# A change to a kernel

A Trainium2 kernel in raw Bass for eight cores. Each change is traced through the code before it is run; then its result is given, and at the end why.

## The inputs

From the reference program:

~~~python
D_MODEL = 1024
BATCH = 16
SEQ = 4096
DEPTH = 2
DEC_BATCH = 8
DEC_SEQ = 64
PAST_LEN = 4096
D_MIX = D_MODEL
POOL_WIDTH = D_MIX // 2
POOL_GROUPS = 4
POOL_GROUP_DIM = POOL_WIDTH // POOL_GROUPS
POOL_WINDOWS = (2, 4, 8, 16)
POOL_KEEP = max(POOL_WINDOWS) - 1
SGU_WIDTH = D_MIX - POOL_WIDTH
SGU_HEADS = 4
SGU_HEAD_DIM = SGU_WIDTH // SGU_HEADS
SGU_CHUNK = 128
D_IN = POOL_WIDTH + 2 * SGU_WIDTH
D_FF = 4 * D_MODEL
N_MOD = 6
EPS = 1e-6
def setup_inputs(seed: int = 0) -> dict:
    key = jax.random.key(seed)
    ks = jax.random.split(key, 20)
    f32 = jnp.float32
    nrm = lambda k, shape: jax.random.normal(k, shape, f32)
    return {
        "x_prompt": nrm(ks[0], (BATCH, SEQ, D_MODEL)),
        "x_sample": nrm(ks[1], (DEC_BATCH, DEC_SEQ, D_MODEL)),
        "state_pool": nrm(ks[2], (DEPTH, DEC_BATCH, POOL_KEEP, POOL_WIDTH)),
        "c_prompt": nrm(ks[3], (BATCH, D_MODEL)),
        "c_sample": nrm(ks[4], (DEC_BATCH, D_MODEL)),
        "w_ada": nrm(ks[5], (DEPTH, D_MODEL, N_MOD * D_MODEL)) * (0.5 * D_MODEL ** -0.5),
        "b_ada": nrm(ks[6], (DEPTH, N_MOD * D_MODEL)) * 0.02,
        "norm_mix_g": 1.0 + 0.05 * nrm(ks[7], (DEPTH, D_MODEL)),
        "w_in": nrm(ks[8], (DEPTH, D_MODEL, D_IN)) * D_MODEL ** -0.5,
        "w_pool": nrm(ks[9], (DEPTH, POOL_GROUPS, POOL_GROUP_DIM, POOL_GROUP_DIM)) * POOL_GROUP_DIM ** -0.5,
        "pool_scale": 1.0 + 0.1 * nrm(ks[10], (DEPTH, POOL_WIDTH)),
        "v_norm_g": 1.0 + 0.05 * nrm(ks[11], (DEPTH, SGU_WIDTH)),
        "v_norm_b": 0.02 * nrm(ks[12], (DEPTH, SGU_WIDTH)),
        "w_spatial": nrm(ks[13], (DEPTH, SGU_HEADS, SGU_CHUNK, SGU_CHUNK)) * SGU_CHUNK ** -0.5,
        "b_spatial": 1.0 + 0.1 * nrm(ks[14], (DEPTH, SGU_HEADS, SGU_CHUNK)),
        "w_out": nrm(ks[15], (DEPTH, D_MIX, D_MODEL)) * D_MIX ** -0.5,
        "norm_ffn_g": 1.0 + 0.05 * nrm(ks[16], (DEPTH, D_MODEL)),
        "w_ff1": nrm(ks[17], (DEPTH, D_MODEL, D_FF)) * D_MODEL ** -0.5,
        "w_ff2": nrm(ks[18], (DEPTH, D_FF, D_MODEL)) * D_FF ** -0.5,
        "final_norm_g": 1.0 + 0.05 * nrm(ks[19], (D_MODEL,)),
    }
~~~

## The kernel

This version passes the check below. Parts that the changes do not touch are left out, as marked.

~~~python
import numpy as np
from contextlib import ExitStack
import concourse.bass as bass
import concourse.mybir as mybir
from concourse.bass_utils import run_bass_kernel_spmd
F32 = mybir.dt.float32
BF16 = mybir.dt.bfloat16
AF = mybir.ActivationFunctionType
ALU = mybir.AluOpType
NCORES = 8
D = 1024
KD = 8
DEPTH = 2
SEQ = 4096
DEC = 64
NTOK = 2 * SEQ + DEC
TILE = 1024
TILEW = TILE + 64
SUB = 512
EPS = 1e-6
RING = 5
NTI = 8
NTL = NTI * DEPTH
# ... lines 24 to 37 left out
class Sub:
    def __init__(self, ti, s):
        self.s = s
        if s == 2:
            self.c0, self.n, self.xj, self.q, self.b = TILE, DEC, 3, None, 2
            self.sample, self.start, self.end, self.g0 = True, False, True, 2 * SEQ
        else:
            self.q = 2 * ti + s
            t0 = (ti % 4) * TILE + s * SUB
            self.c0, self.n, self.xj, self.b = s * SUB, SUB, self.q % 3, ti // 4
            self.sample, self.start, self.end = False, t0 == 0, t0 + SUB == SEQ
            self.g0 = self.b * SEQ + t0
        self.cn = min(128, self.n)
        self.nch = self.n // self.cn
def subs_of(ti):
    return [Sub(ti, s) for s in range(3 if ti == NTI - 1 else 2)]
def norm_order():
    yield (0, 0, 1)
    for i in range(NTL):
        more = (2,) if i // DEPTH == NTI - 1 else ()
        for s in (1,) + more:
            yield (i, s, 1)
        for s in (0, 1) + more:
            yield (i, s, 2)
        if i % 2 == 0:
            if i > 0:
                yield (i - 1, 1, 0)
            yield (i + 1, 0, 1)
        else:
# ... lines 67 to 78 stand in the diff
    dt_in = lambda n, s: nc.dram_tensor(n, s, F32, kind="ExternalInput").ap()
    dt_out = lambda n, s: nc.dram_tensor(n, s, F32, kind="ExternalOutput").ap()
    x_fm = dt_in("x_fm", [128, KD, NTOK])
    smallp_d = dt_in("smallp", [128, NSMALL])
# ... lines 83 to 87 left out
    statein_d = dt_in("statein", [128, DEPTH * 4 * 16])
    w_ada = dt_in("w_ada", [DEPTH, D, 6 * D])
# ... lines 90 to 95 left out
    vout = dt_out("vout", [DEPTH, DEC, 512])
    with ExitStack() as es:
        sb = lambda n, s, d: es.enter_context(nc.sbuf_tensor(n, s, d))
        sem = lambda n: es.enter_context(nc.semaphore(n))
        xs = [sb("xs%d" % j, [128, KD, SUB], F32) for j in range(3)] + [sb("xs3", [128, KD, DEC], F32)]
# ... lines 101 to 132 left out
        statein = sb("statein_sb", [128, DEPTH, 4, 16], F32)
# ... lines 134 to 138 left out
        bsr = [xs[2][:, l, :] for l in range(DEPTH)]
        bank_full = [sem("bank_full%d" % b) for b in range(NBANK)]
        bank_free = [sem("bank_free%d" % b) for b in range(NBANK)]
        ring_full = [sem("ring_full%d" % j) for j in range(RING)]
        x_in = [[sem("x_in%d%d" % (j, k)) for k in range(KD)] for j in range(4)]
        y_out = [[sem("y_out%d%d" % (j, k)) for k in range(KD)] for j in range(4)]
        small_in, state_in, bs_in = sem("small_in"), sem("state_in"), sem("bs_in")
# ... lines 146 to 160 left out
        FREES = []
        def bank(key):
            G[key] = len(G)
            return G[key] % NBANK, G[key] // NBANK
        def full(key):
            return bank_full[G[key] % NBANK], G[key] // NBANK + 1
        def evicted(key):
            return bank_free[G[key] % NBANK], G[key] // NBANK + 1
        def col(c):
            return smallp[:, c:c + 1]
        def sub_no(i, s):
            return 2 * i + s + (1 if i == NTL - 1 else 0)
        def chunks_before(i, s):
            n = 4 * (2 * i + min(s, 2))
            return n + (1 if i == NTL - 1 else 0)
        def tensor_program(e):
            count = {"block": 0, "f1": 0}
            def block_ready(kk):
                i = count["block"]
# ... lines 180 to 187 stand in the diff
                    e.wait_ge(bank_free[b], nb)
                return b
            def spatial_bias(l):
                b = bank_ready(("bt", l))
                for hh in range(4):
                    ins = e.matmul(ps[b][:, hh * 128:(hh + 1) * 128], ones[:, :], WT[:, l * 4 + hh, :], start=True, stop=True)
                ins.then_inc(bank_full[b], 1)
            def ada_block(l, j):
                blk = block_ready(8)
                b = bank_ready(("ada", l, j))
                for m in range(4):
                    for k in range(KD):
                        ins = e.matmul(ps[b][:, m * 3:m * 3 + 3], blk[:, k, m * 128:(m + 1) * 128], scb[:, k, :],
                                       start=k == 0, stop=k == KD - 1)
                ins.then_inc(bank_full[b], 1)
                block_freed(("ada", l, j))
            def stats(i, sub, which):
                n, no = sub.n, NORM_NO[(i, sub.s, which)]
                b = bank_ready(("st", i, sub.s, which))
                for q in range(2):
                    e.wait_ge(sum_step, 3 * (2 * no + q + 1))
                    ins = e.matmul(ps[b][:, :n], ones[:, :], sums[no % 2][q][:, :n], start=q == 0, stop=q == 1)
                ins.then_inc(bank_full[b], 1)
            def pool_in(i, sub, blk):
                for g in range(4):
                    b = bank_ready(("a", i, sub.s, g))
                    for k in range(KD):
                        ins = e.matmul(ps[b][:, :sub.n], blk[:, k, g * 128:(g + 1) * 128], h[:, k, sub.c0:sub.c0 + sub.n],
                                       start=k == 0, stop=k == KD - 1)
                    ins.then_inc(bank_full[b], 1)
# ... lines 218 to 232 left out
            def spatial(i, sub):
                l, cn = i % DEPTH, sub.cn
                e.wait_ge(n_done, chunks_before(i, sub.s) + sub.nch)
                for hh in range(4):
                    b = bank_ready(("sp", i, sub.s, hh))
                    for c in range(sub.nch):
                        ins = e.matmul(ps[b][:, c * cn:(c + 1) * cn], n_t[0:cn, c, hh * 128:(hh + 1) * 128],
                                       WT[0:cn, l * 4 + hh, 0:cn], start=True, stop=True)
                    ins.then_inc(bank_full[b], 1)
            def pool_map(i, sub):
                l, dd = i % DEPTH, (d_t2 if sub.s == 1 else d_t)
                for g in range(4):
                    b = bank_ready(("ya", i, sub.s, g))
                    e.wait_ge(d_done, 4 * sub_no(i, sub.s) + g + 1)
                    e.matmul(ps[b][:, :sub.n], wpool[:, l * 4 + g, :], dd[:, g, :sub.n], start=True,
                             stop=True).then_inc(bank_full[b], 1)
            def out_proj(i, sub, m, blk):
                if m == 0:
                    e.wait_ge(*evicted(("sp", i, sub.s, 3)))
                    e.wait_ge(yb_done, 4 * (sub_no(i, sub.s) + 1))
                    e.wait_ge(*evicted(("ya", i, sub.s, 3)))
                b = bank_ready(("o", i, sub.s, m))
                c = m % 4 * 128
                for k in range(KD):
                    ins = e.matmul(ps[b][:, :sub.n], blk[:, k, c:c + 128], yab[:, k, sub.c0:sub.c0 + sub.n],
                                   start=k == 0, stop=k == KD - 1)
                ins.then_inc(bank_full[b], 1)
# ... lines 260 to 270 left out
            def ff_down(i, half, sub, m, blk):
                if m == 0:
                    e.wait_ge(hid_done, F1_NO[(i, half, sub.s, 15)] + 1)
                b = bank_ready(("f2", i, half, sub.s, m))
                c = m % 2 * 128
                for fc in range(16):
                    ins = e.matmul(ps[b][:, :sub.n], blk[:, fc, c:c + 128], hid[:, fc, sub.c0:sub.c0 + sub.n],
                                   start=fc == 0, stop=fc == 15)
                ins.then_inc(bank_full[b], 1)
            e.wait_ge(ones_done, 1)
            e.wait_ge(scb_done, 1)
            for j in range(4):
                ada_block(0, j)
                if j == 1:
                    stats(0, Sub(0, 0), 1)
            for i in range(NTL):
                ti, l = divmod(i, DEPTH)
                subs = subs_of(ti)
                A, B, C = subs[0], subs[1], (subs[2] if len(subs) > 2 else None)
                late = l == 0 and ti > 0
                bV = block_ready(8)
                for c in range(4):
# ... lines 293 to 300 stand in the diff
                    e.wait_ge(wt_done, 1)
                    for l1 in range(DEPTH):
                        spatial_bias(l1)
                for c in range(4):
                    gate_v(i, B, bV, c)
                if C:
                    stats(i, C, 1)
                spatial(i, A)
                if i == 0:
                    e.wait_ge(wpool_in, 16)
                pool_map(i, A)
                pool_in(i, B, bA)
                gate_u(i, B, bU)
                if C:
# ... lines 315 to 337 stand in the diff
                        stats(i, A, 2)
                if C:
                    for m in range(8):
                        out_proj(i, C, m, bO[m // 4])
                block_freed(("o", i, subs[-1].s, 3))
                block_freed(("o", i, subs[-1].s, 7))
                f1 = []
                for sub in subs:
                    for fc in range(12):
                        if sub is A and fc % 4 == 0:
                            f1.append(block_ready(8))
                        ff_up(i, 0, sub, fc, f1[fc // 4])
                        if sub is A and fc == 2:
                            stats(i, B, 2)
                        if C and sub is B and fc == 1:
# ... lines 353 to 370 stand in the diff
                        for m in range(mb * 2, mb * 2 + 2):
# ... lines 372 to 378 stand in the diff
                    blk = block_ready(8)
                    for sub in subs:
                        for fc in range(fb * 4, fb * 4 + 4):
# ... lines 382 to 388 stand in the diff
                for sub in subs:
                    for m in range(2):
# ... lines 391 to 402 stand in the diff
                        if l == 0:
# ... lines 404 to 417 stand in the diff
                e.preload_act_table_set(name)
            def square(i, sub, which, k):
                n, no = sub.n, count["sq"]
                count["sq"] += 1
                if k % 4 == 0 and no:
                    e.wait_ge(sum_step, 3 * (no // 4))
                if which == 2:
                    e.wait_ge(*evicted(("o", i, sub.s, k)))
                elif which == 1 and i % DEPTH == 0:
                    e.wait_ge(x_in[sub.xj][k], 16 if sub.sample else 16 * (sub.q // 3 + 1))
                else:
                    e.wait_ge(*evicted(("f2", i - which, 1, sub.s, k)))
                e.activation(out=sf[k % 4][:, :n], in_=xs[sub.xj][:, k, :n], func=AF.Square).then_inc(sq_done, 1)
            def root(i, sub, which):
                no, n = NORM_NO[(i, sub.s, which)], sub.n
                if no >= 2:
                    j, s, w = NORM_AT[no - 2]
                    if w:
                        e.wait_ge(nf_done, 8 * (H_NO[(j, s, w)] + 1))
                    else:
                        e.wait_ge(fin_done, 8 * (fin_no(j, s) + 1))
                key = ("st", i, sub.s, which)
                b, r = G[key] % NBANK, rs[no % 2]
                e.wait_ge(*full(key))
                e.activation(out=r[:, :n], in_=ps[b][:, :n], func=AF.Ln, bias=EPS, scale=1.0 / D).then_inc(bank_free[b], 1)
                e.wait_ge(*evicted(key))
                e.activation(out=r[:, :n], in_=r[:, :n], func=AF.Exp, scale=-0.5).then_inc(rs_inv, 1)
            def affine(i, sub, which, k):
# ... lines 446 to 448 left out
                if k == 0:
# ... lines 450 to 455 left out
                    elif i > 0 and not (sub.sample and i == NTL - 2):
# ... lines 457 to 460 left out
            def pool_in(i, sub, g):
                b = G[("a", i, sub.s, g)] % NBANK
                if g == 0:
                    e.wait_ge(halo_in, sub_no(i, sub.s) + 1)
                e.wait_ge(*full(("a", i, sub.s, g)))
                e.activation(out=a_sub[:, g, 16:16 + sub.n], in_=ps[b][:, :sub.n], func=AF.Identity).then_inc(bank_free[b], 1)
# ... lines 467 to 480 left out
            def gate_root(i, sub):
                no = sub_no(i, sub.s)
                e.wait_ge(mv_done, chunks_before(i, sub.s) + sub.nch)
                e.activation(out=sd[0:sub.cn, 0:sub.nch], in_=mv[0:sub.cn, 0:sub.nch, 1], func=AF.Ln, bias=EPS).then_inc(sd_ln, 1)
                e.wait_ge(sd_ln, no + 1)
                e.activation(out=sd[0:sub.cn, 0:sub.nch], in_=sd[0:sub.cn, 0:sub.nch], func=AF.Exp, scale=-0.5).then_inc(sd_inv, 1)
            def pool_map(i, sub):
                l = i % DEPTH
                for g in range(4):
                    b = G[("ya", i, sub.s, g)] % NBANK
                    e.wait_ge(*full(("ya", i, sub.s, g)))
                    e.activation(out=yab[:, g, sub.c0:sub.c0 + sub.n], in_=ps[b][:, :sub.n], func=AF.Identity,
                                 scale=col(C_PSC + l * 4 + g)).then_inc(bank_free[b], 1)
# ... lines 494 to 507 left out
            for k in range(KD):
                square(0, first, 1, k)
            root(0, first, 1)
            for k in range(KD):
                affine(0, first, 1, k)
            for k in range(KD):
                square(0, Sub(0, 1), 1, k)
            for i in range(NTL):
                ti, l = divmod(i, DEPTH)
                subs = subs_of(ti)
                A, B, C = subs[0], subs[1], (subs[2] if len(subs) > 2 else None)
                late = l == 0 and ti > 0
                if late:
                    table("gelu_and_others")
                    for k in range(4):
                        square(i, B, 1, k)
                    gate_v(i, A, 0)
                    gate_v(i, A, 1)
                    for k in range(4, 8):
                        square(i, B, 1, k)
# ... lines 528 to 530 left out
                    root(i, B, 1)
                    affine(i, B, 1, 0)
                    affine(i, B, 1, 1)
                    gate_root(i, A)
                    for g in range(4):
                        pool_in(i, A, g)
# ... lines 537 to 539 left out
                else:
                    root(i, B, 1)
# ... lines 542 to 553 left out
                    pool_in(i, A, 0)
                    affine(i, B, 1, 6)
                    pool_in(i, A, 1)
                    affine(i, B, 1, 7)
                    gate_root(i, A)
                    pool_in(i, A, 2)
                    pool_in(i, A, 3)
                table("gelu_and_others")
                gate_u(i, A)
                if C:
                    for k in range(KD):
                        square(i, C, 1, k)
# ... lines 566 to 577 stand in the diff
                table("gelu_and_others")
                gate_u(i, B)
                if C:
                    gate_v(i, C, 0)
                    for g in range(4):
                        pool_in(i, C, g)
                    gate_u(i, C)
# ... lines 585 to 596 stand in the diff
                    affine(i, A, 2, k)
                for k in range(KD):
                    square(i, B, 2, k)
                for fc in range(12):
                    ff_relu(i, 0, A, fc)
                    if fc == 2:
                        root(i, B, 2)
                    if 3 <= fc < 11:
                        affine(i, B, 2, fc - 3)
                if C:
                    for k in range(KD):
                        square(i, C, 2, k)
                for fc in range(12):
                    ff_relu(i, 0, B, fc)
                    if C and fc == 1:
                        root(i, C, 2)
# ... lines 613 to 617 left out
                for sub in subs:
                    for fc in range(12, 16):
                        ff_relu(i, 0, sub, fc)
                if late:
                    last = Sub(ti - 1, 1)
                    for k in range(KD):
                        square(i - 1, last, 0, k)
                    root(i - 1, last, 0)
                ahead = l == 1 and ti + 1 < NTI
                nxt = Sub(ti + 1, 0) if ahead else None
                for fb in range(4):
                    for sub in subs:
                        for fc in range(fb * 4, fb * 4 + 4):
                            ff_relu(i, 1, sub, fc)
                            if ahead and fb == 0:
                                square(i + 1, nxt, 1, sub.s * 4 + fc)
                            if ahead and fb == 2 and sub is A and fc == 8:
                                root(i + 1, nxt, 1)
                            if ahead and fb == 3 and sub is B:
# ... lines 637 to 640 left out
                if l == 0:
                    for k in range(KD):
                        square(i + 1, A, 1, k)
                    root(i + 1, A, 1)
                    for k in range(KD):
                        affine(i + 1, A, 1, k)
                    for k in range(KD):
                        square(i + 1, B, 1, k)
                else:
                    for k in range(KD):
# ... lines 651 to 661 stand in the diff
                key = ("ada", l, j)
                b = G[key] % NBANK
                e.wait_ge(*full(key))
                c = C_BADA + l * 48 + j * 4
                e.tensor_tensor(out=mod[:, l, j * 4:j * 4 + 4, :], in0=ps[b][:, 0:12].rearrange("p (j b) -> p j b", b=3),
                                in1=smallp[:, c:c + 4].unsqueeze(2).to_broadcast([128, 4, 3]), op=ALU.add).then_inc(bank_free[b], 1)
            def norm_scale(l, which):
                gm, j0, c = (gm1, 8, C_GMIX + l * 8) if which == 1 else (gm2, 32, C_GFFN + l * 8)
                e.wait_ge(*evicted(("ada", l, j0 // 4)))
                e.wait_ge(*evicted(("ada", l, j0 // 4 + 1)))
                e.scalar_tensor_tensor(out=gm[:, l, :, :], in0=mod[:, l, j0:j0 + 8, :], scalar=1.0,
                                       in1=smallp[:, c:c + 8].unsqueeze(2).to_broadcast([128, 8, 3]), op0=ALU.add,
                                       op1=ALU.mult).then_inc(gm_done, 1)
            def sum_up(i, sub, which, k):
                if k % 4 == 0:
                    return
                n, no = sub.n, NORM_NO[(i, sub.s, which)]
                step = 3 * (2 * no + k // 4) + k % 4 - 1
                e.wait_ge(sq_done, 8 * no + k + 1)
                if k % 4 > 1:
                    e.wait_ge(sum_step, step)
                if k % 4 == 3:
                    if no >= 2:
                        j, s, w = NORM_AT[no - 2]
                        e.wait_ge(*full(("st", j, s, w)))
                    out = sums[no % 2][k // 4]
                else:
                    out = sf[0]
                e.tensor_tensor(out=out[:, :n], in0=sf[0][:, :n], in1=sf[k % 4][:, :n], op=ALU.add).then_inc(sum_step, 1)
            def norm_rows(i, sub, which, k):
# ... lines 692 to 696 left out
                e.tensor_tensor(out=nf[f % NNF][:, :n], in0=xs[sub.xj][:, k, :n], in1=rs[no % 2][:, :n],
                                op=ALU.mult).then_inc(nf_done, 1)
            def norm_final(i, sub, k):
                n, no, x = sub.n, NORM_NO[(i, sub.s, 0)], xs[sub.xj]
                e.wait_ge(rs_inv, no + 1)
                e.scalar_tensor_tensor(out=x[:, k, :n], in0=x[:, k, :n], scalar=col(C_GFIN + k), in1=rs[no % 2][:, :n],
                                       op0=ALU.mult, op1=ALU.mult).then_inc(fin_done, 1)
            def halo_before(i, sub):
# ... lines 705 to 708 left out
                if sub.sample:
                    e.wait_ge(state_in, 16)
                    e.tensor_copy(out=a_sub[:, :, 0:16], in_=statein[:, l, :, :]).then_inc(halo_in, 1)
# ... lines 712 to 721 left out
            def pooling(i, sub, g):
# ... lines 723 to 765 left out
            def gate_norm(i, sub):
                l, cn, no = i % DEPTH, sub.cn, sub_no(i, sub.s)
                e.wait_ge(sd_inv, no + 1)
                if sub.s:
                    e.wait_ge(*full(("sp", i, sub.s - 1, 3)))
                for c in range(sub.nch):
                    e.tensor_scalar(n_t[0:cn, c, :], vg[c][0:cn, :], mv[0:cn, c, 0:1], sd[0:cn, c:c + 1], ALU.subtract,
                                    ALU.mult).then_inc(n_done, 1)
# ... lines 774 to 783 left out
            def spatial(i, sub, hh):
                l, n, cn, nch = i % DEPTH, sub.n, sub.cn, sub.nch
# ... lines 786 to 789 left out
                e.wait_ge(*full(("sp", i, sub.s, hh)))
# ... lines 791 to 794 left out
                e.wait_ge(*evicted(("sp", i, sub.s, hh)))
                e.wait_ge(*evicted(("u", i, sub.s, hh)))
                e.tensor_tensor(out=yab[:, 4 + hh, sub.c0:sub.c0 + n], in0=sgu[:, :n], in1=u_t[:, hh, sub.c0:sub.c0 + n],
                                op=ALU.mult).then_inc(yb_done, 1)
            def residual(key, sub, m, gate):
                n, x, l = sub.n, xs[sub.xj], key[1] % DEPTH
                b = G[key] % NBANK
                if key[1] < DEPTH:
                    e.wait_ge(*evicted(("ada", l, (gate + m) // 4)))
                e.wait_ge(*full(key))
                e.scalar_tensor_tensor(out=x[:, m, :n], in0=ps[b][:, :n], scalar=mod[:, l, gate + m, sub.b:sub.b + 1],
                                       in1=x[:, m, :n], op0=ALU.mult, op1=ALU.add).then_inc(bank_free[b], 1)
            def mixed(i, sub, m):
                residual(("o", i, sub.s, m), sub, m, 16)
            def channel(i, half, sub, m):
                residual(("f2", i, half, sub.s, m), sub, m, 40)
# ... lines 811 to 819 left out
            def spatial_bias(l):
# ... lines 821 to 823 left out
                for hh in range(4):
                    e.scalar_tensor_tensor(out=Bt[:, l * 4 + hh, :], in0=ps[b][:, hh * 128:(hh + 1) * 128],
                                           scalar=col(C_BV + l * 4 + hh), in1=bsr[l][:, hh * 128:(hh + 1) * 128],
# ... lines 827 to 831 left out
            for k in range(KD):
                sum_up(0, first, 1, k)
            for j in range(4):
                modulation(0, j)
            norm_scale(0, 1)
            for k in range(KD):
                norm_rows(0, first, 1, k)
            for k in range(KD):
                sum_up(0, Sub(0, 1), 1, k)
            for i in range(NTL):
                ti, l = divmod(i, DEPTH)
                subs = subs_of(ti)
                A, B, C = subs[0], subs[1], (subs[2] if len(subs) > 2 else None)
                late = l == 0 and ti > 0
                halo_before(i, A)
                if late:
                    for k in range(KD):
                        sum_up(i, B, 1, k)
# ... lines 850 to 853 left out
                else:
                    for c in range(4):
                        norm_rows(i, B, 1, 2 * c)
                        norm_rows(i, B, 1, 2 * c + 1)
# ... lines 858 to 863 stand in the diff
                    pooling(i, A, g)
                halo_after(i, A)
                halo_before(i, B)
                if C:
                    for k in range(KD):
                        sum_up(i, C, 1, k)
# ... lines 870 to 884 stand in the diff
                    halo_before(i, C)
                    gate_stats(i, C, 0)
                    for g in range(4):
# ... lines 888 to 909 stand in the diff
                    norm_rows(i, A, 2, k)
                    if k in (2, 4, 6):
                        mixed(i, B, k // 2)
                for m in range(4, 8):
                    mixed(i, B, m)
                    sum_up(i, B, 2, m - 3)
                for k in range(5, 8):
                    sum_up(i, B, 2, k)
                if C:
                    for m in range(8):
                        mixed(i, C, m)
# ... lines 921 to 924 left out
                if C:
                    for k in range(KD):
                        sum_up(i, C, 2, k)
                for fc in range(12):
                    if C and 2 <= fc < 10:
                        norm_rows(i, C, 2, fc - 2)
                    ff_square(i, 0, B, fc)
# ... lines 932 to 947 stand in the diff
                        for m in range(mb * 2, mb * 2 + 2):
                            channel(i, 0, sub, m)
                            if late and mb >= 2 and not sub.sample:
                                norm_final(i - 1, last, (mb - 2) * 4 + sub.s * 2 + m % 2)
                    if late and mb == 0:
# ... lines 953 to 960 stand in the diff
                for fb in range(4):
                    for sub in subs:
                        for fc in range(fb * 4, fb * 4 + 4):
                            ff_square(i, 1, sub, fc)
                            if ahead and fb == 0:
                                sum_up(i + 1, nxt, 1, sub.s * 4 + fc)
# ... lines 967 to 975 stand in the diff
                for sub in subs:
# ... lines 977 to 988 stand in the diff
                        norm_rows(i + 1, A, 1, k)
                    else:
# ... lines 991 to 996 stand in the diff
                        sum_up(i + 1, B, 1, k)
                channel(i, 1, B, 6)
                if l == 0:
                    sum_up(i + 1, B, 1, 5)
                channel(i, 1, B, 7)
                if l == 0:
                    sum_up(i + 1, B, 1, 6)
                    sum_up(i + 1, B, 1, 7)
# ... lines 1005 to 1019 stand in the diff
                i = count["block"]
                count["block"] += 1
                if i >= RING:
                    e.wait_ge(*full(FREES[i - RING]))
                e.dma_start(out=ring[i % RING][:, :].rearrange("p (k n) -> p k n", k=kk), in_=src).then_inc(ring_full[i % RING], 16)
            def load_k(w, l, i):
                load(w[l, :, i * 512:(i + 1) * 512].rearrange("(k p) n -> p k n", p=128), 8)
            def load_f2(l, half, mb):
                load(w_ff2[l, half * 2048:(half + 1) * 2048, mb * 256:(mb + 1) * 256].rearrange("(f p) n -> p f n", p=128), 16)
            for j in range(4):
                load_k(w_ada, 0, j)
            for i in range(NTL):
                l = i % DEPTH
                load_k(w_in, l, 2)
                if i == 0:
# ... lines 1035 to 1068 stand in the diff
            def x_load(q, k):
                t = (q // 8) * SEQ + (q % 8) * SUB
                e.dma_start(out=xs[q % 3][:, k, :], in_=x_fm[:, k, t:t + SUB]).then_inc(x_in[q % 3][k], 16)
            def y_store(i, sub, k):
                e.wait_ge(fin_done, 8 * fin_no(i, sub.s) + k + 1)
                e.dma_start(out=y_fm[:, k, sub.g0:sub.g0 + sub.n], in_=xs[sub.xj][:, k, 0:sub.n]).then_inc(y_out[sub.xj][k], 16)
# ... lines 1075 to 1085 stand in the diff
                l = i % DEPTH
                keep = halo_s if sub.sample else halo
                po = pool_out.rearrange("p (b l g c) -> p b l g c", b=3, l=DEPTH, g=4)[:, sub.b, l, :, :]
                e.wait_ge(halo_out, sub_no(i, sub.s) + 1)
                e.dma_start(out=po, in_=keep[:, l, :, :]).then_inc(pool_stored[sub.b][l], 16)
# ... lines 1091 to 1106 stand in the diff
                for sub in subs:
                    if sub.end:
                        pool_store(i, sub)
                    if sub.sample:
                        e.wait_ge(d_done, 4 * (sub_no(i, 2) + 1))
                        e.dma_start(out=pa[0:DEC, 0:512], in_=gbrow_d[l:l + 1, 0:512].partition_broadcast(DEC)).then_inc(gb_loaded, 16)
                        e.dma_start(out=pb[0:DEC, 0:512], in_=gbrow_d[l:l + 1, 512:1024].partition_broadcast(DEC)).then_inc(gb_loaded, 16)
                        e.wait_ge(gb_done, l + 1)
                        e.dma_start(out=vout[l, :, :], in_=vg[0][0:DEC, :]).then_inc(v_stored, 16)
                if l == 0 and ti > 0:
# ... lines 1117 to 1123 stand in the diff
            for j, n in enumerate((6, 5, 5, 1)):
                for k in range(KD):
                    e.wait_ge(y_out[j][k], 16 * n)
            for b in range(3):
# ... lines 1128 to 1139 left out
def kernel(x_prompt, x_sample, state_pool, c_prompt, c_sample, w_ada, b_ada, norm_mix_g, w_in,
# ... lines 1141 to 1143 left out
    A = lambda a: np.ascontiguousarray(np.asarray(a, dtype=f32))
    x_prompt, x_sample, state_pool = A(x_prompt), A(x_sample), A(state_pool)
    c_prompt, c_sample = A(c_prompt), A(c_sample)
    w_ada, w_in, w_out, w_ff1, w_ff2 = A(w_ada), A(w_in), A(w_out), A(w_ff1), A(w_ff2)
# ... lines 1148 to 1168 left out
    for i in range(NCORES):
        xt = np.concatenate([x_prompt[2 * i], x_prompt[2 * i + 1], x_sample[i]], axis=0)
        x_fm = np.ascontiguousarray(xt.reshape(NTOK, KD, 128).transpose(2, 1, 0))
# ... lines 1172 to 1176 left out
        in_maps.append({
            "x_fm": x_fm, "smallp": sp, "bsrow": bsrow, "gbrow": gbrow, "maskt": maskt, "wspT": wspT,
            "wpool_l": wpool_l, "statein": np.ascontiguousarray(st.reshape(128, -1)),
            "w_ada": w_ada, "w_in": w_in, "w_out": w_out, "w_ff1": w_ff1, "w_ff2": w_ff2,
# ... lines 1181 to 1201 left out
~~~

## The check

Each version is built for the chip and then run in the instruction-level simulator with its race detector on. The run must end, and the outputs must be finite and agree with the reference within bounds. A version can fail by a data race, a semaphore race, a deadlock, NaN or inf, wrong values, a read of memory that it has not written, or a refusal by the build. The simulator fills memory that was never written with NaN and refuses most reads of bytes that still belong to an earlier tile. The race detector takes semaphore waits and drains, with what follows from them, as order. Queue order serves between TensorE's matmuls and transposes, except in the row-tile case below; on another engine it does not order a compute instruction's write after an earlier compute instruction's read, whatever the distance. It also counts as data races, when nothing orders them, two engines on one PSUM bank and 32-partition quadrant, reads included; two matmuls from different row tiles of one tiling mode into one bank and quadrant; and two Pool instructions in which different Q7 cores both read or both write the same 16 partitions, the cores being counted from each operand's start partition. A wait on an engine's compute instruction covers its earlier compute instructions. Most reads of SBUF or PSUM bytes last written under another tensor's name are refused, padding included.

## Change 1, to the kernel above

~~~diff
--- before.py
+++ after.py
@@ -67,12 +67,14 @@
             if i + 1 < NTL:
                 yield (i + 1, 0, 1)
             yield (i, 0, 0)
+    yield (NTL - 1, 2, 0)
     yield (NTL - 1, 1, 0)
-    yield (NTL - 1, 2, 0)
 NORM_NO = {key: n for n, key in enumerate(norm_order())}
 NORM_AT = list(norm_order())
 H_NO = {key: n for n, key in enumerate(k for k in NORM_AT if k[2])}
 def fin_no(i, s):
+    if i // DEPTH == NTI - 1 and s:
+        return 2 * (i // DEPTH) + 3 - s
     return 2 * (i // DEPTH) + s
 def build_nc():
     nc = bass.Bass("TRN2", target_bir_lowering=False)
@@ -180,8 +182,11 @@
                 count["block"] += 1
                 e.wait_ge(ring_full[i % RING], 16 * (i // RING + 1))
                 return ring[i % RING][:, :].rearrange("p (k n) -> p k n", k=kk)
-            def block_freed(key):
-                FREES.append(key)
+            def block_freed(key, at=None):
+                if at is None:
+                    FREES.append(key)
+                else:
+                    FREES.insert(at, key)
             def bank_ready(key):
                 b, nb = bank(key)
                 if nb:
@@ -293,8 +298,12 @@
                     gate_v(i, A, bV, c)
                     if c == (3 if late else 1):
                         stats(i, B, 1)
+                if i == 0:
+                    ada_block(0, 4)
                 bA = block_ready(8)
                 pool_in(i, A, bA)
+                if i == 0:
+                    ada_block(0, 5)
                 bU = block_ready(8)
                 gate_u(i, A, bU)
                 if i == 0:
@@ -315,23 +324,23 @@
                     gate_v(i, C, bV, 0)
                     pool_in(i, C, bA)
                     gate_u(i, C, bU)
-                block_freed(("v", i, subs[-1].s, subs[-1].nch - 1))
-                block_freed(("a", i, subs[-1].s, 3))
+                block_freed(("v", i, subs[-1].s, subs[-1].nch - 1), 4 if i == 0 else None)
+                block_freed(("a", i, subs[-1].s, 3), 6 if i == 0 else None)
                 block_freed(("u", i, subs[-1].s, 3))
                 if i == 0:
-                    for j in range(4, 10):
+                    for j in range(6, 10):
                         ada_block(0, j)
                 spatial(i, B)
                 bO = [block_ready(8)]
-                for m in range(4):
-                    out_proj(i, A, m, bO[0])
-                pool_map(i, B)
-                if C:
-                    spatial(i, C)
-                    pool_map(i, C)
-                bO.append(block_ready(8))
-                for m in range(4, 8):
-                    out_proj(i, A, m, bO[1])
+                for m in range(8):
+                    if m == 4:
+                        bO.append(block_ready(8))
+                    out_proj(i, A, m, bO[m // 4])
+                    if m == 5:
+                        pool_map(i, B)
+                        if C:
+                            spatial(i, C)
+                            pool_map(i, C)
                 for m in range(8):
                     out_proj(i, B, m, bO[m // 4])
                     if m == 1:
@@ -353,18 +362,14 @@
                             stats(i, C, 2)
                 for fb in range(3):
                     block_freed(("f1", i, 0, subs[-1].s, fb * 4 + 3))
-                if i == 0:
-                    ada_block(1, 0)
-                    ada_block(1, 1)
                 blk = block_ready(8)
                 for sub in subs:
                     for fc in range(12, 16):
                         ff_up(i, 0, sub, fc, blk)
                 block_freed(("f1", i, 0, subs[-1].s, 15))
-                if i == 0:
-                    ada_block(1, 2)
-                    ada_block(0, 10)
-                    ada_block(0, 11)
+                if i < DEPTH:
+                    ada_block(l, 10)
+                    ada_block(l, 11)
                 for mb in range(4):
                     blk = block_ready(16)
                     for sub in subs:
@@ -372,7 +377,7 @@
                             ff_down(i, 0, sub, m, blk)
                     block_freed(("f2", i, 0, subs[-1].s, mb * 2 + 1))
                     if i == 0:
-                        ada_block(1, 3 + mb)
+                        ada_block(1, mb)
                     if late and mb == 1:
                         stats(i - 1, Sub(ti - 1, 1), 0)
                 for fb in range(4):
@@ -382,7 +387,7 @@
                             ff_up(i, 1, sub, fc, blk)
                     block_freed(("f1", i, 1, subs[-1].s, fb * 4 + 3))
                     if i == 0:
-                        ada_block(1, 7 + fb)
+                        ada_block(1, 4 + fb)
                     if l == 1 and fb == 1 and ti + 1 < NTI:
                         stats(i + 1, Sub(ti + 1, 0), 1)
                 blk = block_ready(16)
@@ -391,12 +396,16 @@
                         ff_down(i, 1, sub, m, blk)
                 block_freed(("f2", i, 1, subs[-1].s, 1))
                 if i == 0:
-                    ada_block(1, 11)
+                    ada_block(1, 8)
+                    ada_block(1, 9)
                 f2 = []
                 for m in range(2, 8):
                     if m % 2 == 0:
                         f2.append(block_ready(16))
                     ff_down(i, 1, A, m, f2[m // 2 - 1])
+                if C:
+                    for m in range(2, 8):
+                        ff_down(i, 1, C, m, f2[m // 2 - 1])
                 for m in range(2, 8):
                     ff_down(i, 1, B, m, f2[m // 2 - 1])
                     if m == 2:
@@ -404,14 +413,11 @@
                             stats(i + 1, A, 1)
                         else:
                             stats(i, A, 0)
-                if C:
-                    for m in range(2, 8):
-                        ff_down(i, 1, C, m, f2[m // 2 - 1])
-                        if l == 1 and m == 5:
-                            stats(i, B, 0)
+                    if C and l == 1 and m == 4:
+                        stats(i, C, 0)
                 for mb in range(1, 4):
-                    block_freed(("f2", i, 1, subs[-1].s, mb * 2 + 1))
-            stats(NTL - 1, C, 0)
+                    block_freed(("f2", i, 1, 1, mb * 2 + 1))
+            stats(NTL - 1, B, 0)
         def scalar_program(e):
             count = {"nf": 0, "rf": 0, "sq": 0}
             def table(name):
@@ -566,12 +572,14 @@
                 for c in range(4):
                     gate_v(i, B, c)
                 table("natural_log_exp_and_others")
-                gate_root(i, B)
                 if C:
                     root(i, C, 1)
                 pool_map(i, A)
-                for g in range(4):
-                    pool_in(i, B, g)
+                pool_in(i, B, 0)
+                pool_in(i, B, 1)
+                gate_root(i, B)
+                pool_in(i, B, 2)
+                pool_in(i, B, 3)
                 if C:
                     for k in range(KD):
                         affine(i, C, 1, k)
@@ -585,12 +593,12 @@
                 table("natural_log_exp_and_others")
                 if C:
                     gate_root(i, C)
+                pool_map(i, B)
                 for k in range(4):
                     square(i, A, 2, k)
-                pool_map(i, B)
                 if C:
                     pool_map(i, C)
-                for k in range(4, 8):
+                for k in range(4, KD):
                     square(i, A, 2, k)
                 root(i, A, 2)
                 for k in range(KD):
@@ -651,11 +659,11 @@
                         square(i, A, 0, k)
                     root(i, A, 0)
             for k in range(KD):
+                square(NTL - 1, C, 0, k)
+            root(NTL - 1, C, 0)
+            for k in range(KD):
                 square(NTL - 1, B, 0, k)
             root(NTL - 1, B, 0)
-            for k in range(KD):
-                square(NTL - 1, C, 0, k)
-            root(NTL - 1, C, 0)
         def vector_program(e):
             count = {"nf": 0, "step": 0, "fix": 0}
             def modulation(l, j):
@@ -858,6 +866,8 @@
                         gate_stats(i, A, c)
                 if i == 0:
                     spatial_weights()
+                    modulation(0, 4)
+                    modulation(0, 5)
                 pooling(i, A, 0)
                 gate_norm(i, A)
                 for g in range(1, 4):
@@ -870,15 +880,16 @@
                 if i == 0:
                     spatial_bias(0)
                     spatial_bias(1)
+                for hh in range(4):
+                    spatial(i, A, hh)
                 for c in range(4):
                     gate_stats(i, B, c)
-                for hh in range(4):
-                    spatial(i, A, hh)
+                pooling(i, B, 0)
                 gate_norm(i, B)
                 if C:
                     for k in range(KD):
                         norm_rows(i, C, 1, k)
-                for g in range(4):
+                for g in range(1, 4):
                     pooling(i, B, g)
                 halo_after(i, B)
                 if C:
@@ -888,22 +899,22 @@
                         pooling(i, C, g)
                     halo_after(i, C)
                 if i == 0:
-                    for j in range(4, 10):
+                    for j in range(6, 10):
                         modulation(0, j)
                     norm_scale(0, 2)
-                for m in range(4):
-                    spatial(i, B, m)
+                for hh in range(4):
+                    spatial(i, B, hh)
+                if C:
+                    gate_norm(i, C)
+                for m in range(8):
                     mixed(i, A, m)
                     if m > 1:
                         sum_up(i, A, 2, m - 1)
-                if C:
-                    gate_norm(i, C)
-                    for hh in range(4):
-                        spatial(i, C, hh)
+                    if C and m == 5:
+                        for hh in range(4):
+                            spatial(i, C, hh)
+                if C:
                     gate_result(i, C)
-                for m in range(4, 8):
-                    mixed(i, A, m)
-                    sum_up(i, A, 2, m - 1)
                 sum_up(i, A, 2, 7)
                 mixed(i, B, 0)
                 for k in range(KD):
@@ -932,16 +943,12 @@
                 if C:
                     for fc in range(12):
                         ff_square(i, 0, C, fc)
-                if i == 0:
-                    modulation(1, 0)
-                    modulation(1, 1)
                 for sub in subs:
                     for fc in range(12, 16):
                         ff_square(i, 0, sub, fc)
-                if i == 0:
-                    modulation(1, 2)
-                    modulation(0, 10)
-                    modulation(0, 11)
+                if i < DEPTH:
+                    modulation(l, 10)
+                    modulation(l, 11)
                 last = Sub(ti - 1, 1) if late else None
                 for mb in range(4):
                     for sub in subs:
@@ -953,8 +960,8 @@
                         for k in range(KD):
                             sum_up(i - 1, last, 0, k)
                     if i == 0:
-                        modulation(1, 3 + mb)
-                        if mb == 0:
+                        modulation(1, mb)
+                        if mb == 3:
                             norm_scale(1, 1)
                 ahead = l == 1 and ti + 1 < NTI
                 nxt = Sub(ti + 1, 0) if ahead else None
@@ -967,9 +974,7 @@
                             if ahead and fb == 3 and sub is B:
                                 norm_rows(i + 1, nxt, 1, fc - 12)
                     if i == 0:
-                        modulation(1, 7 + fb)
-                        if fb == 2:
-                            norm_scale(1, 2)
+                        modulation(1, 4 + fb)
                 if ahead:
                     for k in range(4, 8):
                         norm_rows(i + 1, nxt, 1, k)
@@ -977,12 +982,20 @@
                     for m in range(2):
                         channel(i, 1, sub, m)
                 if i == 0:
-                    modulation(1, 11)
+                    modulation(1, 8)
+                    modulation(1, 9)
+                    norm_scale(1, 2)
                 after, which = (i + 1, 1) if l == 0 else (i, 0)
                 for m in range(2, 8):
                     channel(i, 1, A, m)
                     sum_up(after, A, which, m - 1)
                 sum_up(after, A, which, 7)
+                if C:
+                    for m in range(2, 8):
+                        channel(i, 1, C, m)
+                if i == NTL - 1:
+                    for k in range(KD):
+                        sum_up(i, C, 0, k)
                 channel(i, 1, B, 2)
                 for k in range(KD):
                     if l == 0:
@@ -991,6 +1004,9 @@
                         norm_final(i, A, k)
                     if k in (2, 6):
                         channel(i, 1, B, 3 if k == 2 else 4)
+                if i == NTL - 1:
+                    for k in range(KD):
+                        norm_final(i, C, k)
                 channel(i, 1, B, 5)
                 if l == 0:
                     for k in range(4):
@@ -1005,15 +1021,8 @@
                 if i == NTL - 1:
                     for k in range(KD):
                         sum_up(i, B, 0, k)
-                if C:
-                    for m in range(2, 8):
-                        channel(i, 1, C, m)
             for k in range(KD):
                 norm_final(NTL - 1, B, k)
-            for k in range(KD):
-                sum_up(NTL - 1, C, 0, k)
-            for k in range(KD):
-                norm_final(NTL - 1, C, k)
         def gpsimd_program(e):
             count = {"block": 0}
             def load(src, kk):
@@ -1035,34 +1044,35 @@
                     e.dma_start(out=WTraw, in_=wspT_d.rearrange("p (a t) -> p a t", t=128)).then_inc(wsp_in, 16)
                     e.dma_start(out=maskb[:, :], in_=maskt_d[:, :]).then_inc(wsp_in, 16)
                     e.dma_start(out=wpool[:, :, :], in_=wpool_d.rearrange("p (a t) -> p a t", t=128)).then_inc(wpool_in, 16)
+                if i == 0:
+                    load_k(w_ada, 0, 4)
                 load_k(w_in, l, 0)
+                if i == 0:
+                    load_k(w_ada, 0, 5)
                 load_k(w_in, l, 1)
                 if i == 0:
-                    for j in range(4, 10):
+                    for j in range(6, 10):
                         load_k(w_ada, 0, j)
                 for j in range(2):
                     load_k(w_out, l, j)
                 for fb in range(3):
                     load_k(w_ff1, l, fb)
-                if i == 0:
-                    load_k(w_ada, 1, 0)
-                    load_k(w_ada, 1, 1)
                 load_k(w_ff1, l, 3)
-                if i == 0:
-                    load_k(w_ada, 1, 2)
-                    load_k(w_ada, 0, 10)
-                    load_k(w_ada, 0, 11)
+                if i < DEPTH:
+                    load_k(w_ada, l, 10)
+                    load_k(w_ada, l, 11)
                 for mb in range(4):
                     load_f2(l, 0, mb)
                     if i == 0:
-                        load_k(w_ada, 1, 3 + mb)
+                        load_k(w_ada, 1, mb)
                 for fb in range(4):
                     load_k(w_ff1, l, 4 + fb)
                     if i == 0:
-                        load_k(w_ada, 1, 7 + fb)
+                        load_k(w_ada, 1, 4 + fb)
                 load_f2(l, 1, 0)
                 if i == 0:
-                    load_k(w_ada, 1, 11)
+                    load_k(w_ada, 1, 8)
+                    load_k(w_ada, 1, 9)
                 for mb in range(1, 4):
                     load_f2(l, 1, mb)
         def sync_program(e):
@@ -1075,11 +1085,8 @@
             def swap(i, sub):
                 for k in range(KD):
                     y_store(i, sub, k)
-                    if k >= 2 and sub.q + 3 < 2 * NTI:
-                        e.wait_ge(y_out[sub.xj][k - 2], 16 * (sub.q // 3 + 1))
-                        x_load(sub.q + 3, k - 2)
                 if sub.q + 3 < 2 * NTI:
-                    for k in range(KD - 2, KD):
+                    for k in range(KD):
                         e.wait_ge(y_out[sub.xj][k], 16 * (sub.q // 3 + 1))
                         x_load(sub.q + 3, k)
             def pool_store(i, sub):
@@ -1091,16 +1098,17 @@
             e.dma_start(out=smallp[:, :], in_=smallp_d[:, :]).then_inc(small_in, 16)
             for k in range(KD):
                 x_load(0, k)
-            e.dma_start(out=statein[:, :, :, :], in_=statein_d.rearrange("p (l g c) -> p l g c", l=DEPTH, g=4)).then_inc(state_in, 16)
+            e.wait_ge(ring_full[2], 16)
+            for k in range(KD):
+                x_load(1, k)
             for l in range(DEPTH):
                 e.dma_start(out=bsr[l], in_=bsrow_d[l:l + 1, :].partition_broadcast(128)).then_inc(bs_in, 16)
-            for k in range(KD):
-                x_load(1, k)
-            for k in range(KD):
-                e.dma_start(out=xs[3][:, k, :], in_=x_fm[:, k, 2 * SEQ:2 * SEQ + DEC]).then_inc(x_in[3][k], 16)
             e.wait_ge(bt_done, 4 * DEPTH)
             for k in range(KD):
                 x_load(2, k)
+            e.dma_start(out=statein[:, :, :, :], in_=statein_d.rearrange("p (l g c) -> p l g c", l=DEPTH, g=4)).then_inc(state_in, 16)
+            for k in range(KD):
+                e.dma_start(out=xs[3][:, k, :], in_=x_fm[:, k, 2 * SEQ:2 * SEQ + DEC]).then_inc(x_in[3][k], 16)
             for i in range(NTL):
                 ti, l = divmod(i, DEPTH)
                 subs = subs_of(ti)
@@ -1117,7 +1125,7 @@
                     swap(i - 1, Sub(ti - 1, 1))
                 if l == 1:
                     swap(i, subs[0])
-            for s in (1, 2):
+            for s in (2, 1):
                 last = Sub(NTI - 1, s)
                 for k in range(KD):
                     y_store(NTL - 1, last, k)
~~~

### Trace

**Step 1. Inventory.**
- `norm_order`, `fin_no`: the last two final norms swap; C gets number 15, B 16.
- `block_freed(key, at)`: can insert into `FREES`.
- PE, i=0: `ada_block(0,4)` and `(0,5)` move before `pool_in` and `gate_u`; V and a frees go in at 4 and 6.
- PE: `pool_map(B)`, with C's `spatial` and `pool_map`, moves after `out_proj(A,5)`.
- PE, vector, gpsimd: ada blocks renumbered; (1,10) and (1,11) move to i=1.
- PE: the last `ff_down` of C goes before B; `stats` C before B.
- Scalar: `gate_root(B)` after two `pool_in`; `pool_map(B)` before the squares; final C before B.
- Vector: `spatial(A)` before `gate_stats(B)`; `pooling(B,0)` before `gate_norm(B)`; all of `spatial(B)` before `mixed`; C's spatial at m=5; tail reordered.
- Sync: `swap` split into stores then loads; startup DMAs reordered behind `ring_full[2]`; last stores swapped.

**Step 2. Does `FREES` match the load order?** At i=0 the loads are ada0-3 (0-3), V (4), ada4 (5), a (6), ada5 (7), u (8), ada6-9 (9-12), o (13,14). The list after `ada_block(0,5)` has ada4 at 4 and ada5 at 5. Inserting V at 4 shifts them to 5 and 6; inserting a at 6 shifts ada5 to 7; u appends at 8. It matches. Block 9 waits FREES[4], V's last read by B, which PE issues before it needs block 9. Later: f1 x3, f1 15, ada10, ada11, then f2/ada(1,mb) pairs, f1/ada(1,4+fb) pairs, f2, ada8, ada9, three f2. The gpsimd loop prints the same order, and `i < DEPTH` stands in both programs. In the last frees `("f2", i, 1, 1, ...)` names B, now the last reader of these blocks.

**Step 3. Are mod and gm written before use?** `mixed` at l=0 waits ada 4 and 5, now evicted earlier. `channel` waits `evicted(("ada", l, 10/11))`; at i=1 `modulation(1,10)` and `(1,11)` precede the channels on vector, and PE issues those blocks before `ff_down`. `norm_scale(1,1)` runs at mb=3, after modulation (1,0) to (1,3); `norm_scale(1,2)` after (1,9), so shifts 6 and 7 are there too. The `gm_done` order stays (0,1),(0,2),(1,1),(1,2). `scb` is now read at i=1 as well; its allocation is left out, so nothing printed shows a reuse of it.

**Step 4. Can the early ada blocks jam the bank ring?** NBANK's definition is left out; the chip has 8 banks, so 8 is used. Counting from vA0=0: vA1 1, stB 2, vA2-3 3-4, ada4 5, aA 6-9, ada5 10, uA 11-14, bt 15-16, vB 17-20, spA 21-24, yaA 25-28, aB 29-32. uA2 (13) needs ada4 free and vB1 (18) needs ada5. Vector does both right after `spatial_weights`. ada5 needs aA issued, which needs only scalar's evictions of vA. spA2-3 (23, 24) need 15 and 16, freed by `spatial_bias`, before vector's `spatial(A)`. No cycle.

**Step 5. The B half on scalar and vector.** `gate_root(B)` waits `mv_done`, set by `gate_stats(B)`, which precedes `pooling(B,0)`. Scalar's `pool_in(B,0)` waits `halo_in`, raised earlier by `halo_before(i, B)`. aB0-3 (29-32) need spA0-3 free, and vector now runs `spatial(A)` before `gate_stats(B)`. `pooling(B,0)` therefore gets its input, and `gate_norm(B)` waits `sd_inv` after two `pool_in` that need nothing later from vector. For C, `sum_up(i, C, 1, k)` still precedes `spatial(A)`, so PE's `stats(i,C,1)`, issued before `spatial(i, A)`, is fed. Hidden waits inside `pooling` are unseen; A already uses this interleaving.

**Step 6. The mixing phase at i=14, 15.** Counting from spB0: spB 0-3, oA0-5 4-9, yaB 10-13, spC 14-17, yaC 18-21, oA6-7 22-23, oB0 24. yaB2 and yaB3 need oA0 and oA1 free. Vector does `mixed` 0, 1, 2 and only then `sum_up(1)`, which waits on scalar's square 1, behind `pool_map(B)`. `pool_map(B)` needs yaB3, hence `mixed(1)`, already done. spC3 (17) needs oA5: `mixed(i, A, 5)` stands before `spatial(i, C, hh)` at `m == 5`. PE's spC waits `n_done`; `gate_norm(C)` sits before the loop and waits the full spB3, already issued. yaC0 needs yaB0, freed by scalar. Square 4 waits the first four sums, the third of which is at m=4. oA6 and oA7 need spC0 and spC1, freed before `mixed(6)`. The chain advances. Without C, oA6 is 14 and needs oA2; it closes too.

**Step 7. WAR on shared scratch.** `gate_norm(C)` overwrites `n_t` behind `e.wait_ge(*full(("sp", i, sub.s - 1, 3)))`. `sgu` reuse is guarded, if at all, in lines 786 to 794, which are left out; the order A, B, C of its users is unchanged. `gate_result` stays after `gate_norm(C)`; sync's loads of `pa` and `pb` wait `d_done` for C.

Could `ff_square` overwrite `hid` while B's last `ff_down` reads it, now that C comes first? Its waits are left out, but before i=15's `ff_square`, vector runs `channel(14, 1, B, m)`, which waits `full(("f2", 14, 1, 1, m))` for every m. That closes it.

**Step 8. The tail at i=15.** The norm order is A(n), C(n+1), B(n+2). Vector: `sum_up` A, channel C 2-7, `sum_up` C, channel B 2, `norm_final` A. Does `sum_up` C block what feeds it? C's squares stand on scalar behind `root(A)`, which waits stA on PE, after B2. With A2-7 at 0-5 and C2-7 at 6-11, B2 (12) needs 4 and stA (13) needs 5, both evicted. stA's sums are done. So `root(A)` runs, then the squares, each finding C's f2 evicted. stC comes after B4: B3, B4, stC (14-16) need 6-8, evicted C banks. `norm_final(C)` precedes channel 5, and B5-7 (17-19) need 9-11. Fine.

`sums` and `rs`: C's predecessor two back is (15,2,2), waited through `full` and `nf_done`; B's is (15,0,0), waited by `full` and `fin_done` 8*(14+1). Finals run 13 (late at i=14), 14, 15, 16, as `fin_no` says. Sync stores s=2 then s=1 at those counts; `y_out` totals 6, 5, 5, 1 are unchanged.

**Step 9. Sync.** `ring_full[2]` at 16: block 7 reuses the slot only after FREES[2], so after PE consumed block 2; only one DMA can meet the wait. Block 2's load has no ring wait, so there is no cycle. `bsr` lives in `xs[2]`, and `x_load(2, k)` still follows `bt_done`. `statein` and `xs[3]` load later, under `state_in` and `x_in[3]`. `swap` waits each `y_out` before its `x_load`.

**Step 10. Weighing.** No fault was met. No new operand shape or engine appears. The riskiest access is the tail's `rs` and `sums` reuse under the swapped finals, closed for `sums` by `sum_up`'s wait on `full` and for `rs` by `root`'s waits, `nf_done` for C and `e.wait_ge(fin_done, 8 * (fin_no(j, s) + 1))` for B, with the matching `norm_order`. The next is C's bank chain at m=5, closed by `if C and m == 5` after `mixed`. What remains is the unseen waits and NBANK. The forecast is a pass.

Verdict before the run: it passes the check (chance of passing: 83 in 100).

### Result

The version passed the check. It also gave the right result on a Trainium2 chip.

## Why change 1 passed

A near version deadlocked:

~~~text
DeadlockException: Deadlock detected!
simulate(): machine quiescent with 5 timeline(s) still parked — deadlock:
  Core 0: PE waits for DVE, DVE waits for ACT, ACT waits for PE.
  Core 0: PE is stuck at I-24203 (EventSemaphore, just before kernel.py:244): n_done (Sem210) is 120 and must be >= 121. DVE I-45217 (TensorScalarPtr, kernel.py:778) would add 1, but comes 9 instructions after I-45208, where DVE is stuck; 9 more instructions would add to it.
[cut]
~~~

From that version to this one:

~~~diff
--- before.py
+++ after.py
@@ -595,7 +595,9 @@
                     gate_root(i, C)
                 pool_map(i, B)
+                for k in range(4):
+                    square(i, A, 2, k)
                 if C:
                     pool_map(i, C)
-                for k in range(KD):
+                for k in range(4, KD):
                     square(i, A, 2, k)
                 root(i, A, 2)
@@ -903,16 +905,15 @@
                 for hh in range(4):
                     spatial(i, B, hh)
-                for m in range(4):
+                if C:
+                    gate_norm(i, C)
+                for m in range(8):
                     mixed(i, A, m)
                     if m > 1:
                         sum_up(i, A, 2, m - 1)
-                if C:
-                    gate_norm(i, C)
-                    for hh in range(4):
-                        spatial(i, C, hh)
+                    if C and m == 5:
+                        for hh in range(4):
+                            spatial(i, C, hh)
+                if C:
                     gate_result(i, C)
-                for m in range(4, 8):
-                    mixed(i, A, m)
-                    sum_up(i, A, 2, m - 1)
                 sum_up(i, A, 2, 7)
                 mixed(i, B, 0)
~~~

The fragile place is the mixing phase of tiles with a third sub-block C. It holds because the three queues interleave. Scalar issues squares 0 to 3 of A before `pool_map(i, C)`, and vector runs `gate_norm(i, C)` before the first `mixed(i, A, m)` and C's `spatial` only after `mixed(i, A, 5)`.

The near version put `pool_map(i, C)` before all eight squares and `gate_norm(i, C)` after four `mixed` calls. At i=14 PE's `spatial` waits for 4·(2·14+2)+1 = 121 counts and sees 120. The adder is vector's `gate_norm`. Vector is likely stuck at `sum_up(i, A, 2, 1)`, waiting for square 1; scalar likely at `pool_map(i, C)`, waiting for a PE result behind that `spatial`.

By the code and eight banks (NBANK is left out), either repair alone would still stall (not run). With late squares, spC1 needs oA3, whose `mixed` follows the stuck `sum_up`. With late `gate_norm` and C's `spatial` at the old place, spC2 needs oA4, evicted only later. The rule comes from the code: a wait may not depend on something queued behind it on its own engine.

The trace in hindsight. Step 6 decided it: it counts the banks and places `mixed(i, A, 5)` before C's `spatial`; it does not spell out that squares 0 to 3 must precede `pool_map(i, C)`. Its "Square 4 waits the first four sums" is false: `3 * (no // 4)` asks for three, since `sum_up` returns at k 0. Step 4's "needs only scalar's evictions of vA" is false: with eight banks aA0 and aA1 reuse ada2's and ada3's, evicted by vector's `modulation`, and ada5 reuses stB's, evicted by `root`. Neither changes the outcome. Steps 4, 6 and 8 rest on the left-out NBANK; steps 3, 5 and 7 leave `scb`, `pooling` and `sgu` to unseen lines. The pass settles those doubts for the simulator, and the chip run gave the right result too.

To carry over. When work for a third sub-block is moved among PE, scalar and vector queues, follow each wait to its producer and list what stands in front of that producer on its own queue, bank evictions included.
